# A change to a kernel

A Trainium2 kernel in Tile. Each change is traced through the code before it is run; then its result is given, and at the end why.

## The inputs

From the reference program:

~~~python
D_MODEL = 1024
BATCH = 1
SEQ = 256
DEPTH = 2
GRID_W = 64
CTX_LEN = 256
HEAD_DIM = 64
N_MIXERS = 4
GROUP_W = D_MODEL // N_MIXERS
MIX_W = N_MIXERS * GROUP_W
A_HEADS = GROUP_W // HEAD_DIM
A_KV_HEADS = A_HEADS // 2
WINDOW = 128
WIN_BLOCK = 128
B_HEADS = GROUP_W // HEAD_DIM
NB_ROWS = 8
NB_COLS = 16
NB_KEY_COLS = 2 * NB_COLS
CONV_W = 3
D_HEADS = GROUP_W // HEAD_DIM
SCAN_CHUNK = 64
LB_FLOOR = 1e-20
ROPE_THETA = 10000.0
AXIS_DIM = HEAD_DIM // 2
PEER_HEADS = 8
PEER_NKEYS = 128
PEER_EXPERTS = PEER_NKEYS * PEER_NKEYS
PEER_DQ = D_MODEL // 4
PEER_TOPK = 16
PEER_TOKEN_BLOCK = 128
N_MOD = 6
EPS = 1e-6
MASK_VALUE = -1e30
SPLIT_SIZES = (A_HEADS * HEAD_DIM, A_KV_HEADS * HEAD_DIM, A_KV_HEADS * HEAD_DIM,
               B_HEADS * HEAD_DIM, B_HEADS * HEAD_DIM, B_HEADS * HEAD_DIM,
               GROUP_W, GROUP_W, GROUP_W,
               GROUP_W, GROUP_W, GROUP_W, GROUP_W, GROUP_W)
IN_W = sum(SPLIT_SIZES)
_drawn_inputs = setup_inputs
def setup_inputs(seed: int = 0) -> dict:
    key = jax.random.key(seed)
    ks = jax.random.split(key, 21)
    nrm = lambda k, shape, s: jax.random.normal(k, shape, jnp.float32) * s
    return {
        'x': nrm(ks[0], (BATCH, SEQ, D_MODEL), 1.0),
        'c': nrm(ks[1], (BATCH, D_MODEL), 1.0),
        'ctx': nrm(ks[2], (BATCH, CTX_LEN, D_MODEL), 1.0),
        'c_ctx': nrm(ks[3], (D_MODEL,), 1.0),
        'w_mod': nrm(ks[4], (DEPTH, D_MODEL, N_MOD * D_MODEL), 0.5 * D_MODEL ** -0.5),
        'b_mod': nrm(ks[5], (DEPTH, N_MOD * D_MODEL), 0.02),
        'norm_mix': 1.0 + nrm(ks[6], (DEPTH, D_MODEL), 0.02),
        'norm_ffn': 1.0 + nrm(ks[7], (DEPTH, D_MODEL), 0.02),
        'w_in': nrm(ks[8], (DEPTH, D_MODEL, IN_W), D_MODEL ** -0.5),
        'conv_w': nrm(ks[9], (DEPTH, CONV_W, GROUP_W), CONV_W ** -0.5),
        'attn_sink': nrm(ks[10], (DEPTH, A_HEADS), 0.5),
        'na_rpb': nrm(ks[11], (DEPTH, B_HEADS, 2 * NB_ROWS - 1, 2 * NB_COLS - 1), 0.1),
        'lb_logits': nrm(ks[12], (DEPTH, GROUP_W), 0.5),
        'group_norm': 1.0 + nrm(ks[13], (DEPTH, MIX_W), 0.02),
        'w_out': nrm(ks[14], (DEPTH, MIX_W, D_MODEL), MIX_W ** -0.5),
        'peer_wq': nrm(ks[15], (DEPTH, D_MODEL, PEER_HEADS * PEER_DQ), D_MODEL ** -0.5),
        'peer_k1': nrm(ks[16], (DEPTH, PEER_NKEYS, PEER_DQ // 2), (PEER_DQ // 2) ** -0.5),
        'peer_k2': nrm(ks[17], (DEPTH, PEER_NKEYS, PEER_DQ // 2), (PEER_DQ // 2) ** -0.5),
        'peer_u': nrm(ks[18], (DEPTH, PEER_EXPERTS, D_MODEL), D_MODEL ** -0.5),
        'peer_v': nrm(ks[19], (DEPTH, PEER_EXPERTS, D_MODEL), PEER_HEADS ** -0.5),
        'final_norm': 1.0 + nrm(ks[20], (D_MODEL,), 0.02),
    }
def setup_inputs(seed=0):
    import zlib
    import numpy as np
    out = dict(_drawn_inputs(seed))
    spreads = {}
    factors = {'norm_mix': 4.002,
     'norm_ffn': 4.656,
     'attn_sink': 8.0,
     'na_rpb': 8.0,
     'group_norm': 4.936,
     'final_norm': 2.962}
    for name, (base, spread) in spreads.items():
        noise = np.random.default_rng([zlib.crc32(name.encode()), seed]).standard_normal(out[name].shape)
        drawn = base * np.exp(spread * noise) if base else spread * noise
        out[name] = jnp.asarray(drawn.astype(out[name].dtype))
    for name, factor in factors.items():
        out[name] = (out[name] * factor).astype(out[name].dtype)
    return out
~~~

## The kernel

This version passes the check below. Parts that the changes do not touch are left out, as marked.

~~~python
import math
from contextlib import ExitStack
import numpy as np
import concourse.bass as bass
import concourse.tile as tile
from concourse import mybir
F32 = mybir.dt.float32
F32R = mybir.dt.float32r
BF16 = mybir.dt.bfloat16
I32 = mybir.dt.int32
U32 = mybir.dt.uint32
U8 = mybir.dt.uint8
# ... lines 13 to 15 left out
PSUM = bass.MemoryType.PSUM
DRAM = bass.MemoryType.DRAM
P = 128
D = 1024
KT = 8
C = 256
T = 512
DEPTH = 2
# ... lines 24 to 26 left out
NE = 128
# ... lines 28 to 44 left out
def _constants():
# ... lines 46 to 75 left out
    out["iota"] = np.tile(np.arange(P, dtype=np.float32), (P, 1))
# ... lines 77 to 82 left out
    dcol = np.clip(kc[None, :] - qc[:, None], -15, 15) + 15
    r = np.arange(4)
    drow = r[None, :] - r[:, None] + 7
    return drow, dcol, ok
def _layout(inp):
    a = {}
    f = lambda v: np.ascontiguousarray(v)
    xT = np.concatenate([inp["ctx"][0], inp["x"][0]], 0).T
# ... lines 91 to 97 stand in the diff
    a["final_norm"] = f(inp["final_norm"].reshape(KT, P).T)
    w = inp["w_in"][:, :, _columns()]
    a["w_in"] = f(w.reshape(DEPTH, KT, P, 2 * len(SLABS), P).transpose(0, 3, 2, 1, 4))
    a["w_out"] = f(inp["w_out"].reshape(DEPTH, KT, P, KT, P).transpose(0, 3, 2, 1, 4))
    a["w_q"] = f(inp["peer_wq"].reshape(DEPTH, KT, P, 16, P).transpose(0, 3, 2, 1, 4))
    a["k12"] = f(np.stack([inp["peer_k1"], inp["peer_k2"]], 1).transpose(0, 3, 1, 2))
    a["uT"] = f(inp["peer_u"].reshape(DEPTH, NE, P, KT, P).transpose(0, 1, 4, 3, 2))
    a["v"] = f(inp["peer_v"].reshape(DEPTH, NE, P, D))
    a["conv_w"] = f(inp["conv_w"].reshape(DEPTH, 3, 2, P).transpose(0, 3, 2, 1))
    a["sink"] = f(inp["attn_sink"])
    a["lb"] = f(inp["lb_logits"].reshape(DEPTH, 2, P).transpose(2, 1, 0))
    drow, dcol, ok = _rpb_index()
    g = inp["na_rpb"][:, :, drow[:, None, :, None], dcol[None, :, None, :]]
    g = np.where(ok[None, None, None, :, None, :], g, np.float32(NEG))
    a["bias"] = f(g.reshape(DEPTH, 4, 2, P, C).transpose(0, 2, 3, 1, 4))
    a.update(_constants())
    return a
class Kernel:
    def __init__(self, tc, A, out, dbg=None):
        self.tc, self.nc, self.A, self.out = tc, tc.nc, A, out
# ... lines 118 to 122 left out
    def t(self, pool, shape, dt=F32, tag=None, bufs=None):
        kw = {} if bufs is None else {"bufs": bufs}
        return pool.tile(shape, dt, tag=tag, name=self.nm(tag), **kw)
    def split(self, pool, src, shape, tag, bufs, low="gpsimd", high="scalar"):
        nc = self.nc
        h = self.t(pool, shape, F32R, tag + "H", bufs)
        lo = self.t(pool, shape, F32R, tag + "L", bufs)
        if high == "scalar":
            nc.scalar.activation(h, src, AF.Copy)
        else:
            nc.vector.tensor_copy(h, src)
        e = nc.gpsimd if low == "gpsimd" else nc.vector
        e.tensor_tensor(lo, src, h.bitcast(F32), op=ALU.subtract)
        return h, lo
# ... lines 137 to 147 stand in the diff
        nc.sync.dma_start(self.ident, A["ident"])
        self.ones = self.t(pool, [P, P], tag="ones")
        nc.sync.dma_start(self.ones, A["ones"])
        self.cos = self.t(pool, [P, C], tag="cos")
        self.sin = self.t(pool, [P, C], tag="sin")
        self.amask = self.t(pool, [P, 2, T], tag="amask")
        self.lmask = self.t(pool, [P, len(LEVELS) + 1, P], U8, tag="lmask")
        self.cmask = self.t(pool, [P, T], tag="cmask")
        self.iota = self.t(pool, [P, P], tag="iota")
        self.iota128 = self.t(pool, [P, P], tag="iota128")
# ... lines 158 to 161 left out
    def consts_late(self, pool):
        nc, A = self.nc, self.A
        m = self.t(pool, [P, len(LEVELS) + 1, P], I32, tag="lm32", bufs=1)
        nc.sync.dma_start(m, A["lmask"])
        nc.vector.tensor_copy(self.lmask, m)
        for n in ("cmask", "cos", "sin", "amask", "iota"):
            nc.sync.dma_start(getattr(self, n), A[n])
        nc.vector.tensor_scalar(self.iota128, self.iota, 128.0, None, op0=ALU.mult)
    def silu_c(self, pool):
        nc = self.nc
        c = self.t(pool, [P, KT, 2], tag="cvec")
        nc.sync.dma_start(c, self.A["cT"])
        a = self.t(pool, [P, KT, 2], tag="cv1")
        l1 = self.t(pool, [P, KT, 2], tag="cv2")
        self.sc = self.t(pool, [P, KT, 2], tag="silu_c")
        self.sigmoid(a, l1, c)
        nc.vector.tensor_tensor(self.sc, c, a, op=ALU.mult)
    def sigmoid(self, out, tmp, z, tmp2=None):
        nc = self.nc
        nc.scalar.activation(tmp, z, AF.Abs)
        nc.scalar.activation(tmp, tmp, AF.Exp, scale=-1.0)
# ... lines 183 to 204 stand in the diff
        nc.scalar.activation(out, out, AF.Exp, scale=-0.5)
    def norm_mod(self, lo, modt, msc, msh, hp, wp, psp, tag):
        nc = self.nc
        n = T - lo
        ps = self.t(psp, [P, T], tag="mm")
        for k in range(KT):
            sq = self.t(wp, [P, T], tag="t2", bufs=5)
            nc.scalar.activation(sq[:, lo:], self.xT[:, k, lo:], AF.Square)
            nc.tensor.matmul(ps[:, lo:], self.ones, sq[:, lo:], start=k == 0, stop=k == KT - 1)
        rstd = self.t(wp, [P, T], tag="t2", bufs=5)
        self.rstd_from(rstd[:, lo:], ps[:, lo:], D)
        H = self.t(hp, [P, KT, T], F32R, tag=tag + "H", bufs=1)
        L = self.t(hp, [P, KT, T], F32R, tag=tag + "L", bufs=1)
        for k in range(KT):
            z = self.t(wp, [P, T], tag="t2", bufs=5)
            for s in range(lo // C, 2):
                c = slice(s * C, s * C + C)
                nc.vector.scalar_tensor_tensor(z[:, c], self.xT[:, k, c], modt[:, msc, k, s:s + 1], rstd[:, c],
                                               op0=ALU.mult, op1=ALU.mult)
                nc.scalar.activation(H[:, k, c], z[:, c], AF.Identity, bias=modt[:, msh, k, s:s + 1])
                nc.vector.scalar_tensor_tensor(L[:, k, c], z[:, c], modt[:, msh, k, s:s + 1],
                                               H[:, k, c].bitcast(F32), op0=ALU.add, op1=ALU.subtract)
# ... lines 227 to 233 stand in the diff
        ps = self.t(psp, [P, T], tag="mm")
        self.mm3(ps[:, lo:], [(w[0][:, k, :], w[1][:, k, :]) for k in range(KT)],
                 [(hx[0][:, k, lo:], hx[1][:, k, lo:]) for k in range(KT)])
        return ps
    def hgrn_lb(self, pool):
        nc = self.nc
        V = nc.vector
        lg = self.t(pool, [P, 2, 2], tag="lbl")
        nc.sync.dma_start(lg, self.A["lb"])
        mx = self.t(pool, [P, 2], tag="lbm")
        V.tensor_tensor(mx, lg[:, :, 0], lg[:, :, 1], op=ALU.max)
        V.tensor_tensor(lg, lg, mx.unsqueeze(2).to_broadcast([P, 2, 2]), op=ALU.subtract)
        e = self.t(pool, [P, 2, 2], tag="lbe")
        nc.scalar.activation(e, lg, AF.Exp)
        s = self.t(pool, [P, 2], tag="lbs")
        V.tensor_tensor(s, e[:, :, 0], e[:, :, 1], op=ALU.add)
        ls = self.t(pool, [P, 2], tag="lbls")
        nc.scalar.activation(ls, s, AF.Ln)
        V.tensor_tensor(lg, lg, ls.unsqueeze(2).to_broadcast([P, 2, 2]), op=ALU.subtract)
        nc.scalar.activation(e, lg, AF.Exp)
        c = self.t(pool, [P, 2], tag="lbc")
        V.tensor_copy(c, lg[:, :, 0])
        a = self.t(pool, [P, 2], tag="lba")
        V.tensor_scalar(a, lg[:, :, 1], LOG_FLOOR, None, op0=ALU.max)
        amc = self.t(pool, [P, 2], tag="lbamc")
        V.tensor_tensor(amc, a, c, op=ALU.subtract)
        namc = self.t(pool, [P, 2], tag="lbnamc")
        V.tensor_scalar(namc, amc, -1.0, None, op0=ALU.mult)
        sc = self.t(pool, [P, 2], tag="lbsc")
        V.tensor_copy(sc, e[:, :, 0])
        of = self.t(pool, [P, 2], tag="lbof")
        V.tensor_scalar(of, e[:, :, 1], 1e-20, 0.0, op0=ALU.subtract, op1=ALU.min)
        self.lb1 = (c, amc, namc, sc, of)
        z = self.t(pool, [P, 1], tag="lb0")
        V.memset(z, -LOG_FLOOR)
        self.lb0 = z
    def gates(self, l, z, ct, k_out, G_out, rev, pool):
        nc = self.nc
        V, S = nc.vector, nc.scalar
# ... lines 273 to 275 left out
        S.activation(a, a, AF.Exp, scale=-1.0)
        S.activation(a, a, AF.Ln, bias=self.one)
        V.scalar_tensor_tensor(ls, z, 0.0, a, op0=ALU.min, op1=ALU.subtract)
        u = self.t(pool, [P, T], tag="t2", bufs=5)
        V.tensor_tensor(u, ls, z, op=ALU.subtract)
# ... lines 281 to 284 left out
        else:
            c, amc, namc, sc, of = [x[:, ct:ct + 1] for x in self.lb1]
            V.tensor_scalar(k_out, u, sc, of, op0=ALU.mult, op1=ALU.add)
        S.activation(a, ls, AF.Abs, bias=namc)
        S.activation(a, a, AF.Exp, scale=-1.0)
        S.activation(a, a, AF.Ln, bias=self.one)
        V.scalar_tensor_tensor(a, ls, amc, a, op0=ALU.max, op1=ALU.add)
# ... lines 292 to 297 left out
    def hgrn(self, l, q, k, G, di, pool, psp, opool):
        nc = self.nc
        V, S, Gp = nc.vector, nc.scalar, nc.gpsimd
        lo = 0 if l == 0 else C
# ... lines 302 to 305 left out
        for d in range(2):
# ... lines 307 to 316 left out
            order = (0, 1, 2) if d == 0 else (1, 0, 3)
            prev = None
            nxt = {0: 1, 1: 2, 2: 3} if d == 0 else {1: 0, 0: 3, 3: 2}
            for n in order:
                pt = self.t(psp, [P, T], tag="tr")
# ... lines 322 to 329 left out
                st = self.t(opool, [P, 2, 64], tag="st", bufs=6)
# ... lines 331 to 344 left out
        for n, s in enumerate(LEVELS + (0,)):
# ... lines 346 to 350 left out
            else:
                nb = ntok // (2 * s)
# ... lines 353 to 370 left out
            for t0 in range(lo // P, 4, 2):
                for hh in range(2):
                    pg = self.t(psp, [P, 2, 2, P], tag="sc")
# ... lines 374 to 398 left out
    def attention(self, name, l, qT, kx, kc, v, heads, tt, y, pool, psp, mask=None, sink=None):
        nc = self.nc
        V, S = nc.vector, nc.scalar
        isctx = tt < 2
        n = C if isctx else T
        rm = self.t(pool, [P, 4], tag="rm", bufs=2)
        rs = self.t(pool, [P, 4], tag="rs", bufs=2)
        Pt = [self.t(pool, [P, 2, T], tag="big", bufs=6) for _ in range(2)]
        Pm = [Pt[h // 2][:, h % 2, :] for h in range(4)]
        src = []
        for h, (qi, ki, half, vc) in enumerate(heads):
            r = slice(half * 64, half * 64 + 64)
            ps = self.t(psp, [P, T], tag="sc")
            qa = qT[r, qi, tt * P:tt * P + P]
            if isctx:
                nc.tensor.matmul(ps[:, :C], qa, kc(ki)[r], start=True, stop=True)
                S.activation(Pm[h][:, :C], ps[:, :C], AF.Copy)
                V.tensor_reduce(rm[:, h:h + 1], ps[:, :C], axis=AX.X, op=ALU.max)
            else:
                nc.tensor.matmul(ps, qa, kx(ki)[r], start=True, stop=True)
                V.tensor_tensor_reduce(Pm[h], ps, mask(h), 1.0, -3.0e38, op0=ALU.add, op1=ALU.max,
                                       accum_out=rm[:, h:h + 1])
        if sink is not None:
            V.tensor_tensor(rm, rm, sink, op=ALU.max)
        nm = self.t(pool, [P, 4], tag="nm", bufs=2)
        V.tensor_scalar(nm, rm, -1.0, None, op0=ALU.mult)
        for h in range(4):
            S.activation(Pm[h][:, :n], Pm[h][:, :n], AF.Exp, bias=nm[:, h:h + 1], accum_out=rs[:, h:h + 1])
        if sink is not None:
            es = self.t(pool, [P, 4], tag="es", bufs=2)
            V.tensor_tensor(es, sink, rm, op=ALU.subtract)
            S.activation(es, es, AF.Exp)
            V.tensor_tensor(rs, rs, es, op=ALU.add)
        rz = self.t(pool, [P, 4], tag="rz", bufs=2)
        V.reciprocal(rz, rs)
        nk = n // P
        for h, (qi, ki, half, vc) in enumerate(heads):
            pt = self.t(psp, [P, 4, P], tag="tr")
            for c in range(nk):
                nc.tensor.transpose(pt[:, c, :], Pm[h][:, c * P:(c + 1) * P], self.ident)
            PT = self.t(pool, [P, 4, P], tag="PT", bufs=2)
            S.activation(PT[:, :nk], pt[:, :nk], AF.Copy)
            po = self.t(psp, [P, 64], tag="o")
            for c in range(nk):
                nc.tensor.matmul(po, PT[:, c, :], v[:, c, vc:vc + 64], start=c == 0, stop=c == nk - 1)
            V.tensor_scalar(y[:, tt, h * 64:h * 64 + 64], po, rz[:, h:h + 1], None, op0=ALU.mult)
    def group_out(self, l, g, y, tts, yT, pool, psp):
        nc = self.nc
        V, S = nc.vector, nc.scalar
        lo = tts[0]
        ss = self.t(pool, [P, 4], tag="ss", bufs=2)
        for tt in tts:
            j = self.t(pool, [P, 256], tag="junk", bufs=1)
            S.activation(j, y[:, tt, :], AF.Square, accum_out=ss[:, tt:tt + 1])
        rstd = self.t(pool, [P, 4], tag="rg", bufs=2)
        self.rstd_from(rstd[:, lo:], ss[:, lo:], 256)
        for tt in tts:
            V.tensor_scalar(y[:, tt, :], y[:, tt, :], rstd[:, tt:tt + 1], None, op0=ALU.mult)
        for ct in range(2):
            pt = self.t(psp, [P, T], tag="tr")
            for tt in tts:
                nc.tensor.transpose(pt[:, tt * P:(tt + 1) * P], y[:, tt, ct * P:(ct + 1) * P], self.ident)
            k = g * 2 + ct
            c = slice(lo * P, T)
            gn = self.gn[l][:, k:k + 1]
# ... lines 464 to 470 stand in the diff
        lo = C if last else 0
        tts = list(range(lo // P, 4))
        with ExitStack() as es:
            hp = es.enter_context(tc.tile_pool(name=f"hp{l}", bufs=1))
            wp = es.enter_context(tc.tile_pool(name=f"wp{l}", bufs=2))
            fp = es.enter_context(tc.tile_pool(name=f"fp{l}", bufs=1))
            psp = es.enter_context(tc.tile_pool(name=f"ps{l}", bufs=2, space=PSUM))
            hx = self.norm_mod(0, modt, 1, 0, hp, fp, psp, "h")
            self.dbg(f"hH{l}", hx[0].bitcast(F32))
            self.dbg(f"hL{l}", hx[1].bitcast(F32))
            def feat(name, ct, lo):
                w = self.w_slab(wp, A["w_in"][l, SLABS.index(name) * 2 + ct])
                return self.proj(w, hx, lo, psp)
            def rows(name, dst, scale=1.0, lo=0):
                for ct in range(2):
                    ps = feat(name, ct, lo)
                    S.activation(dst[:, ct, lo:], ps[:, lo:], AF.Copy, scale=scale)
            def tokens(ps, lo, out):
                x = self.t(fp, [P, T], tag="t2", bufs=5)
                S.activation(x[:, lo:], ps[:, lo:], AF.Copy)
                pt = self.t(psp, [P, 4, P], tag="tr")
                for tt in range(lo // P, 4):
                    nc.tensor.transpose(pt[:, tt, :], x[:, tt * P:(tt + 1) * P], self.ident)
                if out is not None:
                    V.tensor_copy(out, pt)
                return pt
            q = self.t(fp, [P, 2, T], tag="dq")
            rows("dq", q, lo=lo)
            kd, Gd = [], []
            for d in range(2):
                kk = self.t(fp, [P, 2, T], tag=f"dk{d}")
                gg = self.t(fp, [P, 2, T], tag=f"dG{d}")
                for ct in range(2):
                    self.gates(l, feat(("zf", "zb")[d], ct, 0), ct, kk[:, ct, :], gg[:, ct, :], d == 1, fp)
                kd.append(kk)
                Gd.append(gg)
            di = self.t(fp, [P, 4, 256], tag="di")
            for ct in range(2):
                tokens(feat("di", ct, 0), 0, di[:, :, ct * P:(ct + 1) * P])
# ... lines 510 to 515 stand in the diff
            S.activation(ak[:, 0, :], feat("akv", 0, 0), AF.Copy)
            av = self.t(fp, [P, 4, P], tag="av")
            tokens(feat("akv", 1, 0), 0, av)
            swap = [i ^ 16 for i in range(32)]
            for x in (aq[:, 0, C:], aq[:, 1, C:], ak[:, 0, C:]):
                sh = self.t(fp, [P, T], tag="t2", bufs=5)[:, :C]
                V.stream_shuffle(sh, x, mask=swap)
# ... lines 523 to 528 stand in the diff
            for ct in range(2):
                ps = feat("cc", ct, lo)
                V.tensor_tensor(u[:, ct, lo:], u[:, ct, lo:], ps[:, lo:], op=ALU.mult)
                w = self.cw[l]
                V.tensor_scalar(yc[:, ct, lo:], u[:, ct, lo:], w[:, ct, 1:2], None, op0=ALU.mult)
                us = u[:, ct, lo:].rearrange("p (s t) -> p s t", t=C)
                ys = yc[:, ct, lo:].rearrange("p (s t) -> p s t", t=C)
                V.scalar_tensor_tensor(ys[:, :, 1:], us[:, :, :C - 1], w[:, ct, 0:1], ys[:, :, 1:],
                                       op0=ALU.mult, op1=ALU.add)
                V.scalar_tensor_tensor(ys[:, :, :C - 1], us[:, :, 1:], w[:, ct, 2:3], ys[:, :, :C - 1],
                                       op0=ALU.mult, op1=ALU.add)
# ... lines 540 to 552 stand in the diff
                sg = yd[:, lo // P:, ct * P:(ct + 1) * P]
# ... lines 554 to 568 stand in the diff
                    for hh in range(2):
                        b = self.t(fp, [P, 2, T], tag="big", bufs=6)
                        Gp.memset(b[:, :, :C], 0.0)
                        nc.sync.dma_start(b[:, :, C:], A["bias"][l, tt - 2, :, hh * 2:hh * 2 + 2])
# ... lines 573 to 582 stand in the diff
            self.dbg(f"yd{l}", yd)
            self.group_out(l, 0, ya, tts, yT, fp, psp)
            self.group_out(l, 1, yb, tts, yT, fp, psp)
            ps = self.t(psp, [P, T], tag="mm")
            for ct in range(2):
                sq = self.t(fp, [P, T], tag="t2", bufs=5)
                S.activation(sq[:, lo:], yc[:, ct, lo:], AF.Square)
                nc.tensor.matmul(ps[:, lo:], self.ones, sq[:, lo:], start=ct == 0, stop=ct == 1)
            rstd = self.t(fp, [P, T], tag="t2", bufs=5)
            self.rstd_from(rstd[:, lo:], ps[:, lo:], 256)
            for ct in range(2):
                k = 4 + ct
                gn = self.gn[l][:, k:k + 1]
                V.tensor_tensor(yc[:, ct, lo:], yc[:, ct, lo:], rstd[:, lo:], op=ALU.mult)
                S.activation(yT[0][:, k, lo:], yc[:, ct, lo:], AF.Copy, scale=gn)
                V.scalar_tensor_tensor(yT[1][:, k, lo:], yc[:, ct, lo:], gn, yT[0][:, k, lo:].bitcast(F32),
                                       op0=ALU.mult, op1=ALU.subtract)
            self.group_out(l, 3, yd, tts, yT, fp, psp)
            self.dbg(f"yTH{l}", yT[0].bitcast(F32))
            self.dbg(f"yTL{l}", yT[1].bitcast(F32))
# ... lines 603 to 609 left out
        V = self.nc.vector
# ... lines 611 to 618 left out
    def select(self, tt, v16, i16f, pool, psp):
        nc = self.nc
        V, S, Gp = nc.vector, nc.scalar, nc.gpsimd
# ... lines 622 to 626 left out
        for a0, a1, nb in REGIONS:
# ... lines 628 to 653 left out
        V.tensor_scalar(ei, ei, 127, None, op0=ALU.bitwise_and)
        jf = self.t(pool, [P, NHEAD, TOPK], tag="jf", bufs=2)
        V.tensor_copy(jf, ei)
        V.tensor_tensor(eid, eid, jf, op=ALU.subtract)
# ... lines 658 to 661 left out
        V.tensor_reduce(sm, ts, axis=AX.X, op=ALU.add)
        V.reciprocal(sm, sm)
        V.tensor_tensor(ts, ts, sm.unsqueeze(2).to_broadcast([P, NHEAD, TOPK]), op=ALU.mult)
        pt = self.t(psp, [P, 4, P], tag="G")
        for n, x in enumerate((jf, eid, ts)):
            nc.tensor.transpose(pt[:, n, :], x.rearrange("p h k -> p (h k)"), self.ident)
        sl = self.t(pool, [P, 3, P], tag="slots", bufs=2)
        S.activation(sl, pt[:, :3], AF.Copy)
        return sl
    def peer(self, l, modt, side=None):
        nc, A, tc = self.nc, self.A, self.tc
        V, S, Gp = nc.vector, nc.scalar, nc.gpsimd
        last = l == DEPTH - 1
        lo = C if last else 0
        n = T - lo
        tts = list(range(lo // P, 4))
        nsp = NSP1 if last else NSP0
        with ExitStack() as es:
# ... lines 680 to 686 stand in the diff
                ga = self.t(cp, [P, 2, T], tag="ga", bufs=3)
                for e in range(2):
                    w = self.t(cp, [P, KT, P], tag="uraw", bufs=3)
                    nc.sync.dma_start(w, A["uT"][l, i + e])
                    wh, wl = self.split(cp, w, [P, KT, P], "u", 2)
                    ps = self.t(psp, [P, T], tag="S")
                    self.mm3(ps[:, lo:], [(wh[:, k, :], wl[:, k, :]) for k in range(KT)],
                             [(h2[0][:, k, lo:], h2[1][:, k, lo:]) for k in range(KT)])
                    S.activation(ga[:, e, lo:], ps[:, lo:], AF.Gelu_apprx_tanh)
                return ga
            with ExitStack() as e1:
                sp = e1.enter_context(tc.tile_pool(name=f"psm{l}", bufs=1))
                v16 = self.t(sp, [P, 4, 16, 16], tag="v16")
                i16 = self.t(sp, [P, 4, 16, 16], U32, tag="i16")
                i16f = self.t(sp, [P, 4, 16, 16], tag="i16f")
                with tc.tile_pool(name=f"pq{l}", bufs=2) as qp:
                    h2 = self.norm_mod(lo, modt, 4, 3, cp, qp, _Alias(psp, mm="S"), "p")
                    self.dbg(f"h2H{l}", h2[0].bitcast(F32))
                    k12 = self.t(qp, [P, 2, P], tag="k12", bufs=1)
                    nc.sync.dma_start(k12, A["k12"][l])
                    for hq in range(NHEAD):
                        for half in range(2):
                            ws = self.w_slab(qp, A["w_q"][l, hq * 2 + half])
                            ps = self.proj(ws, h2, lo, _Alias(psp, mm="S"))
                            qT = self.t(qp, [P, T], tag="qT", bufs=2)
                            S.activation(qT[:, lo:], ps[:, lo:], AF.Copy)
                            pq = self.t(psp, [P, 4, P], tag="G")
                            for tt in tts:
                                nc.tensor.matmul(pq[:, tt, :], qT[:, tt * P:(tt + 1) * P], k12[:, half, :],
                                                 start=True, stop=True)
                            sc = self.t(qp, [P, 4, P], tag="sck", bufs=2)
                            S.activation(sc[:, tts[0]:], pq[:, tts[0]:], AF.Copy)
                            for tt in tts:
                                self.topk_rows(sc, tt, hq * 2 + half, v16, i16, sp)
                    V.tensor_copy(i16f[:, tts[0]:], i16[:, tts[0]:])
                    iv = i16f[:, tts[0]:].rearrange("p t (h x) k -> p (t h) x k", x=2)[:, :, 0, :]
                    V.tensor_scalar(iv, iv, 128.0, None, op0=ALU.mult)
                with tc.tile_pool(name=f"pg{l}", bufs=1) as gp:
# ... lines 725 to 744 stand in the diff
            with ExitStack() as e2:
                vp = e2.enter_context(tc.tile_pool(name=f"pv{l}", bufs=2))
                acc = self.t(cp if last else vp, [P, KT, T], tag="acc", bufs=1) if not last else None
# ... lines 748 to 766 stand in the diff
                    for d in range(KT):
                        dc = slice(d * P, d * P + P)
                        lhs = [(vh[:, e, dc], vl[:, e, dc]) for e in range(2)]
                        rhs = [(ah[:, e, lo:], al[:, e, lo:]) for e in range(2)]
                        if last:
                            self.mm3(pacc[d // 2][:, d % 2, :], lhs, rhs, start=g == 0 and d % 2 == 0,
                                     stop=g == len(order) - 1, skip=True)
                        else:
                            ps = self.t(psp, [P, T], tag="V", bufs=4)
                            self.mm3(ps, lhs, rhs)
                            if g == 0:
                                V.tensor_copy(acc[:, d, :], ps)
                            else:
                                V.tensor_tensor(acc[:, d, :], acc[:, d, :], ps, op=ALU.add)
                    if side:
                        side(g, vp, psp)
                for d in range(KT):
                    for s in range(lo // C, 2):
                        c = slice(s * C, s * C + C)
# ... lines 786 to 788 left out
    def run(self, stop=None):
        nc, A, tc = self.nc, self.A, self.tc
        V, S = nc.vector, nc.scalar
        with ExitStack() as es:
            cp = es.enter_context(tc.tile_pool(name="cp", bufs=1))
            S.preload_act_table_set("natural_log_exp_and_others")
            self.consts(cp)
            self.xT = self.t(cp, [P, KT, T], tag="xT")
            self.silu_c(cp)
            self.bmod, self.nmix, self.nffn, self.gn, self.cw, self.sink = [], [], [], [], [], []
            for l in range(DEPTH):
                for lst, name, shape in ((self.bmod, "b_mod", [P, 6, KT]), (self.nmix, "norm_mix", [P, KT]),
                                         (self.nffn, "norm_ffn", [P, KT]), (self.gn, "group_norm", [P, KT]),
                                         (self.cw, "conv_w", [P, 2, 3])):
                    t = self.t(cp, shape, tag=f"{name}{l}")
                    nc.gpsimd.dma_start(t, A[name][l])
                    lst.append(t)
                t = self.t(cp, [P, 4], tag=f"sink{l}")
                nc.gpsimd.dma_start(t, A["sink"][l:l + 1, :].to_broadcast([P, 4]))
                self.sink.append(t)
# ... lines 809 to 843 stand in the diff
            if stop == "peer0":
                return
            self.mixers(1, mods[1])
            self.dbg("xT1_1", self.xT)
            self.peer(1, mods[1])
            self.dbg("xT2_1", self.xT)
            with tc.tile_pool(name="fn", bufs=2) as fp, tc.tile_pool(name="fnp", bufs=1, space=PSUM) as fpp:
                ps = self.t(fpp, [P, C], tag="fps")
                for k in range(KT):
                    sq = self.t(fp, [P, C], tag="sq")
                    S.activation(sq, self.xT[:, k, C:], AF.Square)
                    nc.tensor.matmul(ps, self.ones, sq, start=k == 0, stop=k == KT - 1)
                rstd = self.t(fp, [P, C], tag="rstd", bufs=1)
                self.rstd_from(rstd, ps, D)
                o = self.t(fp, [P, KT, C], tag="o", bufs=1)
                for k in range(KT):
                    V.scalar_tensor_tensor(o[:, k, :], self.xT[:, k, C:], fin[:, k:k + 1], rstd,
                                           op0=ALU.mult, op1=ALU.mult)
# ... lines 862 to 867 left out
def kernel(**inputs):
    import concourse.bacc as _bacc
    from concourse.bass_utils import run_bass_kernel_spmd as _run
    inp = {k: np.asarray(v) for k, v in inputs.items()}
    arrays = _layout(inp)
    nc = _bacc.Bacc("TRN2", target_bir_lowering=False, num_devices=1)
    A = {}
    feeds = {}
    for name, a in arrays.items():
        feeds[f"in_{name}_dram"] = a
        A[name] = nc.dram_tensor(f"in_{name}_dram", a.shape, mybir.dt.from_np(a.dtype), kind="ExternalInput").ap()
# ... lines 879 to 884 left out
~~~

## The check

Each version is built for the chip and then run in the instruction-level simulator with its race detector on. The run must end, and the outputs must be finite and agree with the reference within bounds. A version can fail by a data race, a semaphore race, a deadlock, NaN or inf, wrong values, a read of memory that it has not written, or a refusal by the build. The simulator fills memory that was never written with NaN and refuses most reads of bytes that still belong to an earlier tile. Tile gives a tile its slot at its first write; tiles of one tag take their slots in the order in which the code first writes them, while other ready work may be reordered; a deadlock over slots is found when the kernel is built.

## Change 1, to the kernel above

~~~diff
--- before.py
+++ after.py
@@ -91,7 +91,8 @@
     a["xT"] = f(xT.reshape(KT, P, T).transpose(1, 0, 2))
     cT = np.stack([inp["c_ctx"], inp["c"][0]], -1)
     a["cT"] = f(cT.reshape(KT, P, 2).transpose(1, 0, 2))
-    a["w_mod"] = f(inp["w_mod"])
+    a["w_sh1"] = f(inp["w_mod"][0, :, :D].reshape(KT, P, D).transpose(1, 0, 2))
+    a["w_modT"] = f(inp["w_mod"].reshape(DEPTH, D, 6, KT, P).transpose(0, 2, 3, 4, 1))
     a["b_mod"] = f(inp["b_mod"].reshape(DEPTH, 6, KT, P).transpose(0, 3, 1, 2))
     for n in ("norm_mix", "norm_ffn", "group_norm"):
         a[n] = f(inp[n].reshape(DEPTH, KT, P).transpose(0, 2, 1))
@@ -137,11 +138,9 @@
     def mm3(self, ps, lhs, rhs, start=True, stop=True, skip=False):
         nc = self.nc
         n = len(lhs)
-        for k in range(n):
-            (ah, al), (bh, bl) = lhs[k], rhs[k]
-            for m, (x, y) in enumerate(((ah, bh), (ah, bl), (al, bh))):
-                nc.tensor.matmul(ps, x, y, start=start and k == 0 and m == 0,
-                                 stop=stop and k == n - 1 and m == 2, skip_group_check=skip)
+        seq = [(lhs[k][m], rhs[k][0]) for k in range(n) for m in range(2)] + [(lhs[k][0], rhs[k][1]) for k in range(n)]
+        for m, (x, y) in enumerate(seq):
+            nc.tensor.matmul(ps, x, y, start=start and m == 0, stop=stop and m == len(seq) - 1, skip_group_check=skip)
     def consts(self, pool):
         nc, A = self.nc, self.A
         self.ident = self.t(pool, [P, P], tag="ident")
@@ -183,22 +182,43 @@
         nc.scalar.activation(tmp, tmp, AF.Ln, bias=self.one)
         nc.vector.scalar_tensor_tensor(out, z, 0.0, tmp, op0=ALU.min, op1=ALU.subtract)
         nc.scalar.activation(out, out, AF.Exp)
-    def mod_part(self, l, m, modt, wpool, pspool):
-        nc, A = self.nc, self.A
-        ps = self.t(pspool, [P, KT, 2], tag="mm")
-        for half in range(2):
-            w = self.t(wpool, [P, KT, 512], tag="wmod")
-            nc.sync.dma_start(w, A["w_mod"][l, :, m * D + half * 512:m * D + half * 512 + 512]
-                              .rearrange("(k p) n -> p k n", p=P))
-            for q in range(4):
-                d = half * 4 + q
-                for k in range(KT):
-                    nc.tensor.matmul(ps[:, d, :], w[:, k, q * P:(q + 1) * P], self.sc[:, k, :],
-                                     start=k == 0, stop=k == KT - 1)
-        nc.vector.tensor_tensor(modt[:, m], ps, self.bmod[l][:, m].unsqueeze(2).to_broadcast([P, KT, 2]), op=ALU.add)
-    def fold_norm(self, modt, m, norm):
-        self.nc.vector.scalar_tensor_tensor(modt[:, m], modt[:, m], 1.0,
-                                            norm.unsqueeze(2).to_broadcast([P, KT, 2]), op0=ALU.add, op1=ALU.mult)
+    def silu_rows(self, pool, pspool, tag):
+        nc = self.nc
+        rows = self.t(pool, [P, 2, D], tag="silu_rows", bufs=1)
+        for v in range(2):
+            for h in range(2):
+                ps = self.t(pspool, [P, 4, P], tag=tag)
+                for k in range(4):
+                    nc.tensor.matmul(ps[:, k, :], self.sc[:, h * 4 + k, v:v + 1].to_broadcast([P, P]), self.ident,
+                                     start=True, stop=True)
+                nc.scalar.activation(rows[:, v, h * 512:h * 512 + 512], ps.rearrange("p k n -> p (k n)"), AF.Copy)
+        return rows
+    def mod_rows(self, l, m, d, modt, rows, pool, tag, bufs, streams=(0, 1)):
+        nc = self.nc
+        w = self.t(pool, [P, D], tag=tag, bufs=bufs)
+        nc.sync.dma_start(w, self.A["w_modT"][l, m, d])
+        for v in streams:
+            j = self.t(pool, [P, D], BF16, tag="modj", bufs=1)
+            nc.vector.tensor_tensor_reduce(j, w, rows[:, v, :], 1.0, self.bmod[l][:, m, d:d + 1],
+                                           op0=ALU.mult, op1=ALU.add, accum_out=modt[:, m, d, v:v + 1])
+    def mod_first(self, modt, pool, pspool):
+        nc = self.nc
+        w = self.t(pool, [P, KT, D], tag="wsh1")
+        r = self.t(pool, [2, D], tag="sh1row")
+        pt = self.t(pspool, [P, KT, 2], tag="mt")
+        for h in range(2):
+            c = slice(h * 512, h * 512 + 512)
+            nc.sync.dma_start(w[:, :, c], self.A["w_sh1"][:, :, c])
+            ps = self.t(pspool, [2, 512], tag="mm")
+            for k in range(KT):
+                nc.tensor.matmul(ps, self.sc[:, k, :], w[:, k, c], start=k == 0, stop=k == KT - 1)
+            nc.scalar.activation(r[:, c], ps, AF.Copy)
+            for d in range(h * 4, h * 4 + 4):
+                nc.tensor.transpose(pt[:, d, :], r[:, d * P:(d + 1) * P], self.ident[:2, :2])
+        nc.vector.tensor_tensor(modt[:, 0], pt, self.bmod[0][:, 0].unsqueeze(2).to_broadcast([P, KT, 2]), op=ALU.add)
+    def fold_norm(self, modt, m, norm, v=0):
+        self.nc.vector.scalar_tensor_tensor(modt[:, m, :, v:], modt[:, m, :, v:], 1.0,
+                                            norm.unsqueeze(2).to_broadcast([P, KT, 2 - v]), op0=ALU.add, op1=ALU.mult)
     def rstd_from(self, out, ps, n, eng=None):
         nc = self.nc
         nc.scalar.activation(out, ps, AF.Ln, scale=1.0 / n, bias=self.eps)
@@ -227,7 +247,7 @@
         return H, L
     def w_slab(self, pool, src):
         nc = self.nc
-        w = self.t(pool, [P, KT, P], tag="wraw", bufs=2)
+        w = self.t(pool, [P, KT, P], tag="wraw", bufs=3)
         nc.sync.dma_start(w, src)
         return self.split(pool, w, [P, KT, P], "w", 2)
     def proj(self, w, hx, lo, psp):
@@ -464,7 +484,7 @@
             S.activation(yT[0][:, k, c], pt[:, c], AF.Copy, scale=gn)
             V.scalar_tensor_tensor(yT[1][:, k, c], pt[:, c], gn, yT[0][:, k, c].bitcast(F32),
                                    op0=ALU.mult, op1=ALU.subtract)
-    def mixers(self, l, modt):
+    def mixers(self, l, modt, rest=None):
         nc, A, tc = self.nc, self.A, self.tc
         V, S, Gp = nc.vector, nc.scalar, nc.gpsimd
         last = l == DEPTH - 1
@@ -510,6 +530,7 @@
             self.dbg(f"dk0{l}", kd[0])
             self.dbg(f"dG0{l}", Gd[0])
             self.dbg(f"dG1{l}", Gd[1])
+            of = self.hgrn(l, q, kd, Gd, di, fp, psp, fp)
             aq = self.t(fp, [P, 2, T], tag="aq")
             rows("aq", aq, 0.125, lo)
             ak = self.t(fp, [P, 1, T], tag="ak")
@@ -523,6 +544,11 @@
                 Gp.tensor_tensor(sh, sh, self.sin, op=ALU.mult)
                 V.tensor_tensor(x, x, self.cos, op=ALU.mult)
                 V.tensor_tensor(x, x, sh, op=ALU.add)
+            ya = self.t(fp, [P, 4, 256], tag="ya")
+            ahead = [(0, 0, 0, 0), (1, 0, 0, 0), (0, 0, 1, 64), (1, 0, 1, 64)]
+            for tt in tts:
+                self.attention("a", l, aq, lambda ki: ak[:, ki, :], lambda ki: ak[:, ki, :C], av, ahead, tt, ya, fp, psp,
+                               mask=lambda h: self.amask[:, tt - 2, :], sink=self.sink[l])
             u = self.t(fp, [P, 2, T], tag="big", bufs=6)
             yc = self.t(fp, [P, 2, T], tag="yc")
             rows("cx", u, lo=lo)
@@ -540,13 +566,6 @@
             for ct in range(2):
                 ps = feat("cb", ct, lo)
                 V.tensor_tensor(yc[:, ct, lo:], yc[:, ct, lo:], ps[:, lo:], op=ALU.mult)
-            bq = self.t(fp, [P, 2, T], tag="bq")
-            rows("bq", bq, 0.125, lo)
-            bk = self.t(fp, [P, 2, T], tag="bk")
-            rows("bk", bk)
-            bv = self.t(fp, [P, 4, 256], tag="bv")
-            for ct in range(2):
-                tokens(feat("bv", ct, 0), 0, bv[:, :, ct * P:(ct + 1) * P])
             yd = self.t(fp, [P, 4, 256], tag="yd")
             for ct in range(2):
                 pt = tokens(feat("dg", ct, lo), lo, None)[:, lo // P:, :]
@@ -554,15 +573,21 @@
                 tmp = self.t(fp, [P, T], tag="t2", bufs=5)[:, :T - lo].rearrange("p (t c) -> p t c", c=P)
                 self.sigmoid(sg, tmp, pt)
                 V.tensor_tensor(sg, sg, pt, op=ALU.mult)
-            yT = (self.t(hp, [P, KT, T], F32R, tag="hH"), self.t(hp, [P, KT, T], F32R, tag="hL"))
-            ya = self.t(fp, [P, 4, 256], tag="ya")
+            for tt in tts:
+                yv = yd[:, tt, :].rearrange("p (c h d) -> p h c d", c=2, h=2)
+                for hh in range(2):
+                    V.tensor_tensor(yv[:, hh], of(tt, hh), yv[:, hh], op=ALU.mult)
+            if rest:
+                rest(wp)
+            bq = self.t(fp, [P, 2, T], tag="dk0")
+            rows("bq", bq, 0.125, lo)
+            bk = self.t(fp, [P, 2, T], tag="dk1")
+            rows("bk", bk)
+            bv = self.t(fp, [P, 4, 256], tag="dG0")
+            for ct in range(2):
+                tokens(feat("bv", ct, 0), 0, bv[:, :, ct * P:(ct + 1) * P])
             yb = self.t(fp, [P, 4, 256], tag="yb")
-            of = self.hgrn(l, q, kd, Gd, di, fp, psp, fp)
-            ahead = [(0, 0, 0, 0), (1, 0, 0, 0), (0, 0, 1, 64), (1, 0, 1, 64)]
             bhead = [(0, 0, 0, 0), (0, 0, 1, 64), (1, 1, 0, 128), (1, 1, 1, 192)]
-            for tt in tts:
-                self.attention("a", l, aq, lambda ki: ak[:, ki, :], lambda ki: ak[:, ki, :C], av, ahead, tt, ya, fp, psp,
-                               mask=lambda h: self.amask[:, tt - 2, :], sink=self.sink[l])
             for tt in tts:
                 bias = []
                 if tt >= 2:
@@ -573,10 +598,7 @@
                         bias.append(b)
                 self.attention("b", l, bq, lambda ki: bk[:, ki, :], lambda ki: bk[:, ki, :C], bv, bhead, tt, yb, fp, psp,
                                mask=lambda h: bias[h // 2][:, h % 2, :])
-            for tt in tts:
-                yv = yd[:, tt, :].rearrange("p (c h d) -> p h c d", c=2, h=2)
-                for hh in range(2):
-                    V.tensor_tensor(yv[:, hh], of(tt, hh), yv[:, hh], op=ALU.mult)
+            yT = (self.t(hp, [P, KT, T], F32R, tag="hH"), self.t(hp, [P, KT, T], F32R, tag="hL"))
             self.dbg(f"ya{l}", ya)
             self.dbg(f"yb{l}", yb)
             self.dbg(f"yc{l}", yc)
@@ -680,7 +702,7 @@
             cp = es.enter_context(tc.tile_pool(name=f"pc{l}", bufs=1))
             dp = es.enter_context(tc.tile_pool(name=f"pd{l}", bufs=1, space=DRAM))
             psp = es.enter_context(tc.tile_pool(name=f"pp{l}", bufs=2, space=PSUM))
-            Gd = self.t(dp, [NE, P, T], tag="gd")
+            Gd = self.t(dp, [P, 8, NE, 64], tag="gd")
             sp_d = self.t(dp, [NE, P, T], tag="spd")
             loads = {}
             def u_pair(i):
@@ -725,20 +747,20 @@
                     for tt in tts:
                         sl = self.select(tt, v16, i16f, sp, psp)
                         self.dbg(f"slots{l}_{tt}", sl)
-                        st = self.t(gp, [P, NE, P], tag="gst")
-                        for t0 in range(0, P, 4):
-                            pg = self.t(psp, [P, 4, P], tag="G")
-                            for t in range(t0, t0 + 4):
-                                Y = self.t(sp, [P, P], tag="Y", bufs=4)
-                                V.tensor_scalar(Y, self.iota, sl[:, 0, t:t + 1], sl[:, 2, t:t + 1],
-                                                op0=ALU.is_equal, op1=ALU.mult)
-                                X = self.t(sp, [P, P], tag="X", bufs=4)
-                                V.tensor_scalar(X, self.iota128, sl[:, 1, t:t + 1], None, op0=ALU.is_equal)
-                                nc.tensor.matmul(pg[:, t - t0, :], Y, X, start=True, stop=True)
-                            S.activation(st[:, :, t0:t0 + 4], pg.rearrange("p t i -> p i t"), AF.Copy)
-                        for q in range(4):
-                            r = slice(q * 32, q * 32 + 32)
-                            nc.sync.dma_start(Gd[r, :, tt * P:(tt + 1) * P].rearrange("i j t -> j i t"), st[:, r, :])
+                        for b in range(2):
+                            st = self.t(gp, [P, NE, 64], tag="gst", bufs=2)
+                            for t0 in range(0, 64, 4):
+                                pg = self.t(psp, [P, 4, P], tag="G")
+                                for t in range(4):
+                                    x = b * 64 + t0 + t
+                                    Y = self.t(sp, [P, P], tag="Y", bufs=4)
+                                    V.tensor_scalar(Y, self.iota, sl[:, 0, x:x + 1], sl[:, 2, x:x + 1],
+                                                    op0=ALU.is_equal, op1=ALU.mult)
+                                    X = self.t(sp, [P, P], tag="X", bufs=4)
+                                    V.tensor_scalar(X, self.iota128, sl[:, 1, x:x + 1], None, op0=ALU.is_equal)
+                                    nc.tensor.matmul(pg[:, t, :], Y, X, start=True, stop=True)
+                                S.activation(st[:, :, t0:t0 + 4], pg.rearrange("p t i -> p i t"), AF.Copy)
+                            nc.sync.dma_start(Gd[:, tt * 2 + b], st)
                     for i in range(0, nsp, 2):
                         ga = u_pair(i)
                         nc.sync.dma_start(sp_d[i:i + 2, :, lo:].rearrange("i j t -> j i t"), ga[:, :, lo:])
@@ -748,19 +770,27 @@
                 if last:
                     pacc = [self.t(psp, [P, 2, C], tag=f"pa{b}", bufs=1) for b in range(4)]
                 order = list(range(nsp, NE, 2)) + list(range(0, nsp, 2))
+                def fetch(i):
+                    if i >= nsp:
+                        return u_pair(i)
+                    ga = self.t(cp, [P, 2, T], tag="ga", bufs=3)
+                    nc.sync.dma_start(ga[:, :, lo:], sp_d[i:i + 2, :, lo:].rearrange("i j t -> j i t"))
+                    return ga
+                nxt = fetch(order[0])
                 for g, i in enumerate(order):
-                    if i >= nsp:
-                        ga = u_pair(i)
-                    else:
-                        ga = self.t(cp, [P, 2, T], tag="ga", bufs=3)
-                        nc.sync.dma_start(ga[:, :, lo:], sp_d[i:i + 2, :, lo:].rearrange("i j t -> j i t"))
-                    gt = self.t(vp, [P, 2, T], tag="gt")
-                    nc.sync.dma_start(gt[:, :, lo:], Gd[i:i + 2, :, lo:].rearrange("i j t -> j i t"))
-                    V.tensor_tensor(gt[:, :, lo:], gt[:, :, lo:], ga[:, :, lo:], op=ALU.mult)
+                    ga = nxt
+                    if g + 1 < len(order):
+                        nxt = fetch(order[g + 1])
+                    nb = n // 64
+                    gt = self.t(vp, [P, 8, 2, 64], tag="gt")
+                    nc.sync.dma_start(gt[:, :nb], Gd[:, lo // 64:, i:i + 2, :])
+                    V.tensor_tensor(ga[:, :, lo:].rearrange("p e (b t) -> p e b t", t=64),
+                                    ga[:, :, lo:].rearrange("p e (b t) -> p e b t", t=64),
+                                    gt[:, :nb].rearrange("p b e t -> p e b t"), op=ALU.mult)
                     ah = self.t(vp, [P, 2, T], F32R, tag="ah")
                     al = self.t(vp, [P, 2, T], F32R, tag="al")
-                    S.activation(ah[:, :, lo:], gt[:, :, lo:], AF.Copy)
-                    V.tensor_tensor(al[:, :, lo:], gt[:, :, lo:], ah[:, :, lo:].bitcast(F32), op=ALU.subtract)
+                    S.activation(ah[:, :, lo:], ga[:, :, lo:], AF.Copy)
+                    V.tensor_tensor(al[:, :, lo:], ga[:, :, lo:], ah[:, :, lo:].bitcast(F32), op=ALU.subtract)
                     w = self.t(vp, [P, 2, D], tag="vraw")
                     nc.sync.dma_start(w, A["v"][l, i:i + 2].rearrange("i j d -> j i d"))
                     vh, vl = self.split(vp, w, [P, 2, D], "v", 2, low="vector")
@@ -809,35 +839,36 @@
             fin = self.t(cp, [P, KT], tag="fin")
             nc.gpsimd.dma_start(fin, A["final_norm"])
             mods = [self.t(cp, [P, 6, KT, 2], tag=f"mod{l}") for l in range(DEPTH)]
-            with tc.tile_pool(name="wm", bufs=3) as wm, tc.tile_pool(name="wmp", bufs=2, space=PSUM) as wmp:
-                for m in (0, 1):
-                    self.mod_part(0, m, mods[0], wm, wmp)
-                    if m == 0:
-                        nc.sync.dma_start(self.xT, A["xT"])
-                self.fold_norm(mods[0], 1, self.nmix[0])
-                self.consts_late(wm)
-                for m in (2, 3, 4, 5):
-                    self.mod_part(0, m, mods[0], wm, wmp)
-                self.fold_norm(mods[0], 4, self.nffn[0])
-            self.hgrn_lb(cp)
+            with tc.tile_pool(name="sr", bufs=1) as srp:
+                with tc.tile_pool(name="wm", bufs=1) as wm, tc.tile_pool(name="wmp", bufs=2, space=PSUM) as wmp:
+                    nc.sync.dma_start(self.xT, A["xT"])
+                    rows = self.silu_rows(srp, wmp, "mm")
+                    self.mod_first(mods[0], wm, wmp)
+                    for d in range(KT):
+                        self.mod_rows(0, 1, d, mods[0], rows, wm, "wmod", 4)
+                    self.fold_norm(mods[0], 1, self.nmix[0])
+                    self.consts_late(wm)
+                self.hgrn_lb(cp)
+                def rest(pool):
+                    for m in (2, 3, 4, 5):
+                        for d in range(KT):
+                            self.mod_rows(0, m, d, mods[0], rows, pool, "wraw", 3)
+                    self.fold_norm(mods[0], 4, self.nffn[0])
+                self.mixers(0, mods[0], rest)
             self.dbg("mod0", mods[0])
-            self.mixers(0, mods[0])
             self.dbg("xT1_0", self.xT)
             if stop == "mix0":
                 return
+            todo = [(m, d) for m in range(6) for d in range(KT)]
             def side(g, vp, psp):
-                if g >= 48:
-                    return
-                m, d = g // KT, g % KT
-                w = self.t(vp, [P, KT, P], tag="wmod1")
-                nc.sync.dma_start(w, A["w_mod"][1, :, g * P:(g + 1) * P].rearrange("(k p) n -> p k n", p=P))
-                ps = self.t(psp, [P, 2], tag="G")
-                for k in range(KT):
-                    nc.tensor.matmul(ps, w[:, k, :], self.sc[:, k, :], start=k == 0, stop=k == KT - 1)
-                V.tensor_tensor(mods[1][:, m, d], ps, self.bmod[1][:, m, d:d + 1].to_broadcast([P, 2]), op=ALU.add)
-                if g == 47:
-                    self.fold_norm(mods[1], 1, self.nmix[1])
-                    self.fold_norm(mods[1], 4, self.nffn[1])
+                if g == 0:
+                    self.rows1 = self.silu_rows(vp, psp, "G")
+                elif todo:
+                    m, d = todo.pop(0)
+                    self.mod_rows(1, m, d, mods[1], self.rows1, vp, "wmod1", 2, (0, 1) if m < 2 else (1,))
+                    if not todo:
+                        self.fold_norm(mods[1], 1, self.nmix[1])
+                        self.fold_norm(mods[1], 4, self.nffn[1], 1)
             self.peer(0, mods[0], side)
             self.dbg("mod1", mods[1])
             self.dbg("xT2_0", self.xT)
~~~

### Trace

Step 1. The hunks, in order.
- `_layout`: `w_mod` becomes `w_sh1` [P,KT,D] and `w_modT` [DEPTH,6,KT,P,D].
- `mm3`: the three products are reordered within one PSUM group.
- `mod_part` goes. `silu_rows` (tag `silu_rows`, PSUM tag by argument), `mod_rows` (`wmod`/`wraw`/`wmod1`, `modj` BF16) and `mod_first` (`wsh1`, `sh1row`, PSUM `mt`, `mm`) come. `fold_norm` gains `v`.
- `w_slab`: `wraw` 2 to 3 slots.
- `mixers`: `hgrn`, attention "a" and the `of` product move up; `rest(wp)` is called; `bq`, `bk`, `bv` take tags `dk0`, `dk1`, `dG0`; `yT` moves down.
- `peer`: `Gd` becomes [P,8,NE,64]; `gst` is two half tiles; `fetch` runs one pair ahead; `gt` is reshaped and the product lands in `ga`.
- `run`: pool `sr`, `rest`, and a `side` with `todo`.

Step 2. Modulation layout. `reshape(DEPTH, D, 6, KT, P).transpose(0, 2, 3, 4, 1)` puts output feature m*1024 + d*128 + p on partition p of `w_modT[l, m, d]`, with inputs 0..1023 along the row. `bmod[p, m, d]` and `modt[p, m, d, v]` follow the same split. The indices agree.

Step 3. `silu_rows`. The stationary operand is `self.sc[:, h*4+k, v:v+1].to_broadcast([P, P])`, the moving one `self.ident`. Each output row m gets sum_p sc[p]*ident[p,n] = sc[n]. For v=0,h=0,k=0 this fills columns 0..127 of `rows[:,0]`; for v=1,h=1,k=3 columns 896..1023. Does the second `start=True` in a bank damage the first? The Trainium skill's PSUM page says the first-matmul flag clears bits over the bank but not data, and each group here is a single finished matmul. The columns are disjoint, so data stays. [P,4,P] fp32 is 2048 bytes, one bank.

Step 4. `mod_first`. `ps` [2,512] accumulates sc[:,k,:]ᵀ·w[:,k,c] over k=0..7: a [2,512] row block. `r[:, c]` is copied, then d=0..3 (h=0) and 4..7 (h=1) transpose [2,128] to `pt[:, d, :]` with a 2x2 identity. All sixteen columns of `pt` are written before the add with `bmod[0][:, 0]`. PSUM tags `mm` and `mt` with two slots use four banks.

Step 5. `mod_rows`. `tensor_tensor_reduce(j, w, rows[:, v, :], 1.0, bmod[:, m, d:d+1], op0=mult, op1=add, accum_out=...)` has the form used in `attention`, except that the ops there are add and max on a PSUM input, and that here the initial value is a [P,1] fp32 operand and the main output BF16. VectorE reads pointer scalars and computes in fp32; all operands are SBUF and start at partition 0. The accumulator target is fp32; only the discarded `j` is narrow. How the builder judges a BF16 main output beside an fp32 accumulator, and an operand as initial value, is not printed; this stays a residual risk.

Step 6. Is every modulation entry written before use? Layer 0: m=0 by `mod_first`, m=1 by eight `mod_rows`, then fold; `norm_mod(0, modt, 1, 0…)` reads only these. m=2..5 are written in `rest`, before the end of `mixers`. Layer 1: `order` has 64 entries. g=0 builds `rows1`; g=1 pops (0,0); g=48 pops (5,7), empties `todo` and folds; g=49..63 find it empty. For m>=2 only v=1 is written, and the fold of m=4 uses `v=1`, matching [P,KT,1]. `peer` with lo=256 runs `s in range(1, 2)`, so v=0 is not read there by `norm_mod`. Lines 603 to 609 and 786 to 788, which apply the gates, are left out.

Step 7. `mm3`. The sequence is ah·bh, al·bh for each k, then ah·bl for each k: the same three products, one start, one stop. For `pacc`, d even at g=0 starts and clears the bank; d odd then finds clear bits and overwrites; later g accumulate. No later start falls in those banks.

Step 8. Mixer order. `bq` in `dk0`, `bk` in `dk1`, `bv` in `dG0`: each is 4096 bytes, like the former tile. Could a reader of `kd` or `Gd` come after the new first write and close a cycle? `hgrn` and all `of(tt, hh)` calls stand before `bq`; even a lazy `of` is done by then. `yT` reuses `hH`/`hL`; the last reader of `hx` is `feat("bv", 1, 0)`, above every write to `yT`.

Step 9. Slots across the move. Attention "a" takes two `big` tiles per tt and releases them within the trip; `u` takes one later. The tag that holds `of`'s result is left out (374 to 398). If it lay in `t2`, the RoPE and `tokens` uses between would compete for five slots; the printed lines cannot settle it. PSUM `mm`, `tr`, `sc`, `o` remain two each. `rest` puts [P,1024] tiles in `wraw`, the same 4096 bytes, each read within its call; `modj` has no reader to hold it.

Step 10. `Gd` round trip. `st[j, i, t]` for tt=0,b=0 goes to `Gd[:, 0]`; tt=3,b=1 to block 7. x = b*64+t0+t runs 0..63, then 64..127. The reader takes `Gd[:, lo // 64:, i:i + 2, :]`: lo=0 gives eight blocks, lo=256 gives blocks 4..7, with nb=4. The view `p b e t -> p e b t` matches `ga` split as (b t). On the last layer only blocks 4..7 are written, and only those read. The DRAM tile is tracked by the framework.

Step 11. Prefetch. At trip g, `ga` of g and of g+1 are live; `ga` has three slots. At g=0 the first `fetch` precedes the loop; at g=63 none is issued. `S`, `uraw`, `uH`, `uL` are consumed inside `u_pair`. `sp_d[i]` for i<nsp was stored earlier. No cycle: every holder is finished by work earlier in the code.

Step 12. Space in `pv0`, per partition. `acc` 16384, `gt` 8192, `ah` 8192, `al` 8192, `vraw` 16384, `vH` 16384, `vL` 16384, `wmod1` 8192, `silu_rows` 8192, `modj` 2048: 108544. `pc0`: pH+pL 32768, `uraw` 12288, `uH`+`uL` 16384, `ga` 12288: 73728. Pool `cp`: `xT` 16384 plus large constants 10240, `lmask` near 1000 (the length of LEVELS is left out). That makes about 209900. Small tiles add about 2200 with 32-byte rounding: near 212100. The SBUF page's usable space is about 208 KiB. It fits with less than 1 KiB, subject to unseen constants (lines 158 to 161).

Step 13. Space elsewhere. `gst` is 2 x 32768, equal to the old 65536. Layer 0's mixer loses 12288 (`bq`, `bk`, `bv`) and gains 4096 + 2048 + 8192, a net 2048. That total cannot be formed.

Step 14. Weighing. No certain fault appears. The riskiest remaining points are the tight `pv0` sum and builder acceptance of the operand initial value. The riskiest new access is the partial `mods[1]`, closed by `(0, 1) if m < 2 else (1,)` together with `range(lo // C, 2)`. The forecast is a pass, with a build refusal over space the likeliest way to be wrong.

Verdict before the run: it passes the check (chance of passing: 77 in 100).

### Result

The version passed the check.

## Why change 1 passed

A near version read memory that it had not written, or went out of bounds:

~~~text
RuntimeError: Attempt to read data for sbuf tensor mod1_31_113 (id: 36) accessed memory that's partially uninitialized
~~~

From that version to this one:

~~~diff
--- before.py
+++ after.py
@@ -217,7 +217,7 @@
                 nc.tensor.transpose(pt[:, d, :], r[:, d * P:(d + 1) * P], self.ident[:2, :2])
         nc.vector.tensor_tensor(modt[:, 0], pt, self.bmod[0][:, 0].unsqueeze(2).to_broadcast([P, KT, 2]), op=ALU.add)
-    def fold_norm(self, modt, m, norm):
-        self.nc.vector.scalar_tensor_tensor(modt[:, m], modt[:, m], 1.0,
-                                            norm.unsqueeze(2).to_broadcast([P, KT, 2]), op0=ALU.add, op1=ALU.mult)
+    def fold_norm(self, modt, m, norm, v=0):
+        self.nc.vector.scalar_tensor_tensor(modt[:, m, :, v:], modt[:, m, :, v:], 1.0,
+                                            norm.unsqueeze(2).to_broadcast([P, KT, 2 - v]), op0=ALU.add, op1=ALU.mult)
     def rstd_from(self, out, ps, n, eng=None):
         nc = self.nc
@@ -869,5 +869,5 @@
                     if not todo:
                         self.fold_norm(mods[1], 1, self.nmix[1])
-                        self.fold_norm(mods[1], 4, self.nffn[1])
+                        self.fold_norm(mods[1], 4, self.nffn[1], 1)
             self.peer(0, mods[0], side)
             self.dbg("mod1", mods[1])
~~~

The easiest place to break is layer 1's modulation, because `side` no longer writes all of it. `mod_rows` gets `(0, 1) if m < 2 else (1,)`, so for m = 2 to 5 only column v = 1 of `mods[1]` is written.

`self.fold_norm(mods[1], 4, self.nffn[1], 1)` narrows both the read and the write to `modt[:, m, :, v:]`, with `norm` broadcast to `[P, KT, 2 - v]`: eight written columns, v = 1. The fold of m = 1 keeps v = 0, which is right because both streams are written there. Later, `norm_mod` in `peer` has lo = 256, so `range(lo // C, 2)` visits only s = 1.

The near version folded `modt[:, m]`, both columns, for m = 4 as well. Its run stopped with `sbuf tensor mod1_31_113` and `partially uninitialized`. The message names the tensor but not the instruction; since the two versions differ only in `fold_norm` and its last call, that fold is the reader.

The rule, that never-written memory is NaN and such a read is refused, comes from the check and the message. On a chip the near version's stale column would probably be folded and then ignored by `norm_mod`; not run.

The trace in hindsight. Step 6 decided it: it counted `todo` from g = 1 to g = 48, saw that m >= 2 writes only v = 1, and matched the fold with `v=1` to [P,KT,1]. That is the place where the near version stopped.

The sums of step 12 recount: 108544 and 73728.

The pass settles for the build step 5's doubt about the BF16 main output and the operand initial value, and step 12's doubt about space. Steps 6, 9 and 12 leaned on left-out lines: the gates, the tag of the `of` result, the length of LEVELS and the unseen constants. No fault from them was met. Step 14 named the partial `mods[1]` as riskiest access, though it quoted the stream choice and `norm_mod`'s range rather than the fold's `v`.

To carry over. When a change stops computing one column of a tile, check every later instruction over that tile, in-place folds included, for a slice that still spans the unwritten column.
